# A change to a kernel

A Trainium2 kernel in raw Bass. Each change is traced through the code before it is run; then its result is given, and at the end why.

## The inputs

From the reference program:

~~~python
D_MODEL = 1024
BATCH = 1
SEQ = 2048
DEPTH = 1
DEC_BATCH = 1
DEC_SEQ = 64
PAST_LEN = 128
CHUNK = 64
HEAD_DIM = 64
MIX_WIDTH = D_MODEL
EPS = 1e-6
SCALE = HEAD_DIM ** -0.5
NEG = -1e30
A_HEADS = 8
A_LEFT_CHUNKS = 8
A_BAND = A_LEFT_CHUNKS + 1
A_CTX = A_LEFT_CHUNKS * CHUNK
MAX_REL = 128
A_WIDTH = A_HEADS * HEAD_DIM
B_HEADS = 8
B_KV_HEADS = 2
B_GROUP = B_HEADS // B_KV_HEADS
WINDOW = 128
B_LEFT_CHUNKS = WINDOW // CHUNK
B_BAND = B_LEFT_CHUNKS + 1
B_CTX = WINDOW
B_WIDTH = B_HEADS * HEAD_DIM
B_KV_WIDTH = B_KV_HEADS * HEAD_DIM
ROPE_THETA = 10000.0
IN_COLS = 3 * A_WIDTH + B_WIDTH + 2 * B_KV_WIDTH
IN_SPLITS = [A_WIDTH, 2 * A_WIDTH, 3 * A_WIDTH, 3 * A_WIDTH + B_WIDTH, 3 * A_WIDTH + B_WIDTH + B_KV_WIDTH]
D_FF = 2816
CONV_W = 3
kernel_name = "hybrid_chunkband_swa_sink_convffn_step"
_drawn_inputs = setup_inputs
def setup_inputs(seed: int = 0) -> dict:
    key = jax.random.key(seed)
    ks = jax.random.split(key, 21)
    def nrm(k, shape, scale=1.0):
        return scale * jax.random.normal(k, shape, jnp.float32)
    a_len = min(A_CTX, PAST_LEN)
    b_len = min(B_CTX, PAST_LEN)
    return {
        "x_prompt": nrm(ks[0], (BATCH, SEQ, D_MODEL)),
        "x_sample": nrm(ks[1], (DEC_BATCH, DEC_SEQ, D_MODEL)),
        "cache_a_k": nrm(ks[2], (DEPTH, DEC_BATCH, a_len, A_HEADS, HEAD_DIM)),
        "cache_a_v": nrm(ks[3], (DEPTH, DEC_BATCH, a_len, A_HEADS, HEAD_DIM)),
        "cache_b_k": nrm(ks[4], (DEPTH, DEC_BATCH, b_len, B_KV_HEADS, HEAD_DIM)),
        "cache_b_v": nrm(ks[5], (DEPTH, DEC_BATCH, b_len, B_KV_HEADS, HEAD_DIM)),
        "state_conv": nrm(ks[6], (DEPTH, DEC_BATCH, CONV_W - 1, D_FF)),
        "norm_attn": 1.0 + nrm(ks[7], (DEPTH, D_MODEL), 0.05),
        "w_in": nrm(ks[8], (DEPTH, D_MODEL, IN_COLS), D_MODEL ** -0.5),
        "q_norm_a": 1.0 + nrm(ks[9], (DEPTH, HEAD_DIM), 0.05),
        "k_norm_a": 1.0 + nrm(ks[10], (DEPTH, HEAD_DIM), 0.05),
        "rel_bias_a": nrm(ks[11], (DEPTH, A_HEADS, 2 * MAX_REL + 1), 0.1),
        "q_norm_b": 1.0 + nrm(ks[12], (DEPTH, HEAD_DIM), 0.05),
        "k_norm_b": 1.0 + nrm(ks[13], (DEPTH, HEAD_DIM), 0.05),
        "sinks_b": nrm(ks[14], (DEPTH, B_HEADS), 0.5),
        "w_out": nrm(ks[15], (DEPTH, MIX_WIDTH, D_MODEL), MIX_WIDTH ** -0.5),
        "norm_ffn": 1.0 + nrm(ks[16], (DEPTH, D_MODEL), 0.05),
        "w_gate_up": nrm(ks[17], (DEPTH, D_MODEL, 2 * D_FF), D_MODEL ** -0.5),
        "conv_w": nrm(ks[18], (DEPTH, CONV_W, D_FF), CONV_W ** -0.5),
        "conv_b": nrm(ks[19], (DEPTH, D_FF), 0.01),
        "w_down": nrm(ks[20], (DEPTH, D_FF, D_MODEL), D_FF ** -0.5),
    }
def setup_inputs(seed=0):
    import zlib
    import numpy as np
    out = dict(_drawn_inputs(seed))
    spreads = {}
    factors = {'q_norm_a': 8.0, 'rel_bias_a': 6.605, 'q_norm_b': 8.0, 'sinks_b': 64.0, 'conv_b': 8.0}
    for name, (base, spread) in spreads.items():
        noise = np.random.default_rng([zlib.crc32(name.encode()), seed]).standard_normal(out[name].shape)
        drawn = base * np.exp(spread * noise) if base else spread * noise
        out[name] = __import__('jax').numpy.asarray(drawn.astype(out[name].dtype))
    for name, factor in factors.items():
        out[name] = (out[name] * factor).astype(out[name].dtype)
    return out
~~~

## The kernel

This version passes the check below. Parts that the changes do not touch are left out, as marked.

~~~python
from contextlib import ExitStack
import concourse.bass as bass
from concourse import mybir
from concourse.alu_op_type import AluOpType as ALU
F32 = mybir.dt.float32
F32R = mybir.dt.float32r
BF16 = mybir.dt.bfloat16
ACT = mybir.ActivationFunctionType
AX = mybir.AxisListType
P = 128
D_MODEL = 1024
SEQ = 2048
DEC = 64
PAST = 128
TOKENS = SEQ + DEC
# ... lines 16 to 18 left out
HEADS = 8
# ... lines 20 to 24 left out
KD = D_MODEL // P
N_BLOCKS = 3
BLOCK = TOKENS // N_BLOCKS
KF = D_FF // P
SUBS = 2
SUB = BLOCK // SUBS
PASSES = ((0, 0), (0, 1), (1, 0))
ds = bass.ds
class Memory:
    def __init__(self, nc, ctx, stage, barrier=True):
        self.nc, self.ctx, self.stage, self.barrier, self.sems = nc, ctx, stage, barrier, []
        ctx.callback(self.clear)
    def clear(self):
        self.nc.clear_and_free_semaphores(self.sems)
        if self.barrier:
            self.nc.all_engine_barrier()
    def sbuf(self, name, shape, dtype=F32):
        return self.ctx.enter_context(self.nc.sbuf_tensor(f"{self.stage}_{name}", shape, dtype))
    def psum(self, name, shape, dtype=F32):
        return self.ctx.enter_context(self.nc.psum_tensor(f"{self.stage}_{name}", shape, dtype))
    def sem(self, name):
        self.sems.append(self.nc.alloc_semaphore(f"{self.stage}_{name}"))
        return self.sems[-1]
# ... lines 48 to 56 left out
PART_SIZES = (2, 4, 4, 4, 4, 4)
# ... lines 58 to 61 left out
class WeightSums:
    def __init__(self, m, pieces, w_quads, t_gu, t_dn, parts=None):
        self.nc, self.first, self.count = m.nc, pieces[0], pieces[1] - pieces[0]
        self.w_quads, self.t_gu, self.t_dn, self.list = w_quads, t_gu, t_dn, weight_pieces()
        self.parts = parts or [m.sbuf(f"quads{i}", [P, 2, 4, P], F32R) for i in range(3)]
        self.ld, self.st = ([m.sem(f"{n}{i}") for i in range(3)] for n in ("quads_ld", "w_st"))
        self.sum_ok, self.hi_ok, self.lo_ok = (m.sem(n) for n in ("wsum_ok", "whi_ok", "wlo_ok"))
    def load(self, n):
        at = n - self.first
        if at >= self.count:
            return
        if at > 2:
            self.nc.gpsimd.wait_ge(self.st[at % 3], 16 * (at // 3))
        self.nc.gpsimd.dma_start(self.parts[at % 3][:, 1].bitcast(F32), self.w_quads[n]).then_inc(self.ld[at % 3], 16)
# ... lines 76 to 104 left out
class Passed:
    def __init__(self, nc, ctx, w_quads, t_gu, t_dn):
        m = Memory(nc, ctx, "passed")
        self.prep = WeightSums(m, (PREPARED[0][0], PREPARED[1][1]), w_quads, t_gu, t_dn)
        with ExitStack() as before:
            self.last_operands = [before.enter_context(nc.sbuf_tensor(f"project_h1_{part}", [P, KD, P], F32R))[:] for part in ("hi", "lo")]
        self.raw = m.sbuf("raw", [P, HEADS + HEADS + 2, P])
        self.bias = m.sbuf("bias", [P, HEADS, 2 * P])
        self.far = m.sbuf("far", [P, HEADS, 2])
        self.ident = m.sbuf("ident", [P, P])
        self.raw0_ld, self.bias_ld, self.bias_sub, self.bias_set, self.last_st = (
            m.sem(n) for n in ("raw0_ld", "bias_ld", "bias_sub", "bias_set", "last_st"))
# ... lines 117 to 119 left out
def load_raw(eng, raw, q_a, k_a, qk_b, c, w, sem):
    by_heads = "f (a p) n -> p (f a) n"
    twice(eng, raw[:, 0:HEADS, 0:w], q_a[:, :, c:c + w].rearrange(by_heads, p=HEAD), sem)
    twice(eng, raw[:, HEADS:2 * HEADS, 0:w], k_a[:, :, c:c + w].rearrange(by_heads, p=HEAD), sem)
    twice(eng, raw[:, 2 * HEADS:, 0:w], qk_b[HEADS // 2:, :, c:c + w].rearrange(by_heads, p=HEAD), sem)
def project(nc, passed, x_tiles, x_rows, w_in, gains, gains_rope, rope_rows, ident, rel, q_a, k_a, qk_b, v_all, rel_rows):
    TILES = TOKENS // P + 1
# ... lines 127 to 129 left out
    COLS = 2304
    KP = 2
    PIECES = [(c, k) for c in range(NC) for k in range(0, KD, KP)]
    HA, HB = 16, 10
    with ExitStack() as ctx:
# ... lines 135 to 142 left out
        with ExitStack() as before:
            w_raw = before.enter_context(nc.sbuf_tensor("project_w_raw", [P, KD, COLS], F32))[:]
# ... lines 145 to 152 left out
        g_in = m.sbuf("g_in", [P, KD + 2])
# ... lines 154 to 170 left out
        const_ld, rope_ld, x_ld, xt_ld, cs_ld, rel_st = (
            m.sem(n) for n in ("const_ld", "rope_ld", "x_ld", "xt_ld", "cs_ld", "rel_st"))
        w_ld = [m.sem(f"w_ld{i}") for i in range(len(PIECES))]
        w_hi_ok, w_lo_ok = m.sem("w_hi_ok"), m.sem("w_lo_ok")
# ... lines 175 to 188 left out
        def _(sp):
            def load_x(t):
# ... lines 191 to 193 left out
                sp.dma_start(x_raw[:, :, 0:w], x_tiles[t, :, :, 0:w]).then_inc(x_ld, 16)
# ... lines 195 to 204 left out
            def load_w(n):
                c, k = PIECES[n]
                first, width = CHUNKS[c]
                sp.dma_start(raw_piece(n), w_in[:, KD * first + k * width:KD * first + (k + KP) * width].rearrange("p (a n) -> p a n", a=KP))\
                    .then_inc(w_ld[n], 16)
            def store_b(t):
                c0, w = place(t)
                sp.wait_ge(cpb_ok, 2 * (t + 1))
                sp.dma_start(qk_b[:, :, c0:c0 + w].rearrange("k p n -> p k n"), ot_b[:, :, 0:w])\
                    .then_inc(st_b if t + 1 < TILES else passed.last_st, 16)
            def store_a(t):
                c0, w = place(t)
                sp.wait_ge(cpa_ok, 2 * t + 1)
                sp.dma_start(q_a[:, :, c0:c0 + w].rearrange("k p n -> p k n"), ot_a[:, 0:4, 0:w])\
                    .then_inc(st_a if t + 1 < TILES else passed.last_st, 16)
                sp.wait_ge(cpa_ok, 2 * t + 2)
                sp.dma_start(k_a[:, :, c0:c0 + w].rearrange("k p n -> p k n"), ot_a[:, 4:8, 0:w])\
                    .then_inc(st_a if t + 1 < TILES else passed.last_st, 16)
            def store_v(t):
# ... lines 224 to 226 left out
                sp.dma_start(v_all[c0:c0 + w, :], v_sb[0:w, :])\
                    .then_inc(st_v if t + 1 < TILES else passed.last_st, 16)
            def load_attention():
# ... lines 230 to 233 left out
                sp.dma_start(passed.bias[:], bass.AP(rel_rows.tensor, P - 1, [[row - 1, P], [rel_rows.shape[2], HEADS], [1, 2 * P]]))\
                    .then_inc(passed.bias_ld, 16)
                sp.dma_start(passed.far[:], rel_rows[:, :, 0:2]).then_inc(passed.bias_ld, 16)
# ... lines 237 to 272 left out
        def _(pe):
            def chunk(t, c):
# ... lines 275 to 283 left out
                for k in range(KD):
                    if t == 0:
                        pe.wait_ge(w_lo_ok, c * KD + k + 1)
# ... lines 287 to 309 left out
            for t in range(TILES):
                chunk(t, QB)
                if t == 1:
                    pe.wait_ge(const_ld, 2 * 16)
# ... lines 314 to 326 left out
        def _(act):
# ... lines 328 to 340 left out
            def split_h(t):
                w = place(t)[1]
                act.wait_ge(x_ld, 16 * (t + 1))
# ... lines 344 to 346 left out
            def split_w(n):
                c, k = PIECES[n]
                first, width = CHUNKS[c]
                act.wait_ge(w_ld[n], 16)
                for i in range(KP):
                    nc.scalar.activation(w_hi[:, k + i, first:first + width], raw_piece(n)[:, i, :], ACT.Copy,
                                         scale=g_in[:, k + i:k + i + 1]).then_inc(w_hi_ok, 1)
# ... lines 354 to 367 left out
            def values(t, c, first, width, at):
                w = place(t)[1]
                if c == KV:
# ... lines 371 to 373 left out
                    else:
                        act.wait_ge(w_lo_ok, KP * len(PIECES))
# ... lines 376 to 394 left out
            nc.scalar.dma_start(g_in[:], gains).then_inc(const_ld, 16)
            nc.scalar.dma_start(ident_sb[:], ident).then_inc(const_ld, 16)
# ... lines 397 to 399 left out
            act.wait_ge(const_ld, 2 * 16)
# ... lines 401 to 435 left out
        def _(dve):
# ... lines 437 to 440 left out
            def low_w(n):
                c, k = PIECES[n]
                first, width = CHUNKS[c]
                for i in range(KP):
                    dve.wait_ge(w_hi_ok, KP * n + i + 1)
                    nc.vector.scalar_tensor_tensor(w_lo[:, k + i, first:first + width], raw_piece(n)[:, i, :],
                                                   g_in[:, k + i:k + i + 1],
                                                   w_hi[:, k + i, first:first + width].bitcast(F32), ALU.mult, ALU.subtract)\
                        .then_inc(w_lo_ok, 1)
# ... lines 450 to 547 left out
            dve.wait_ge(const_ld, 2 * 16)
            nc.vector.tensor_scalar(g_q[:], g_in[:, KD:KD + 1], SCALE, None, ALU.mult).then_inc(gains_ok, 1)
# ... lines 550 to 573 left out
            bias, far = passed.bias, passed.far
            dve.wait_ge(passed.bias_ld, 2 * 16)
            for h in range(HEADS):
                nc.vector.tensor_scalar(bias[:, h, :], bias[:, h, :], far[:, h, 0:1], None, ALU.subtract)\
                    .then_inc(passed.bias_sub, 1)
            dve.wait_ge(passed.bias_sub, HEADS)
            nc.vector.memset(bias[0:CHUNK, :, 2 * P - CHUNK:], NEG).then_inc(passed.bias_set, 1)
        @block.gpsimd
        def _(pool):
            pool.wait_ge(w_lo_ok, KP * len(PIECES))
# ... lines 584 to 590 stand in the diff
    FULL = 5
    NEAR = 2 * P
    HALF = FULL * P // 2
    KV_A, KV_B = HEADS, 2
    NKEY = KV_A + KV_B
    PAIRS_A, PAIRS_B = 4, 4
    T_BUFS = 6
    V_FEATURES = PAIRS_A * P + P
# ... lines 599 to 601 left out
    with ExitStack() as ctx:
        m = Memory(nc, ctx, "attend", barrier=False)
        v = m.sbuf("v", [P, TILES, V_FEATURES])
        keys = m.sbuf("keys", [P, NKEY, SEQ], F32R)
        raw, bias, ident_sb = passed.raw, passed.bias, passed.ident
        cache = m.sbuf("cache", [P, NKEY, P])
        raw_b = m.sbuf("raw_b", [P, HEADS, P])
        prep = passed.prep
# ... lines 610 to 628 left out
        ld, ld_b, const_ld, cache_ld = m.sem("ld"), m.sem("ld_b"), m.sem("const_ld"), m.sem("cache_ld")
# ... lines 630 to 633 left out
        s_ok, biased, max_ok, exp_ok, t_ok, t_act, t_dve, pv_ok, rden_ok, o_ok = (
            m.sem(n) for n in ("s_ok", "biased", "max_ok", "exp_ok", "t_ok", "t_act", "t_dve", "pv_ok", "rden_ok", "o_ok"))
        r_ok = m.sem("r_ok")
        o_st = [m.sem(f"o_st_{x}") for x in "ab"]
        def window(n, mixer):
            if n == TILES:
                return CACHE * P, 2 * P
            w = min(n + 1, FULL if mixer == "a" else 2)
            return (n + 1 - w) * P, w * P
        def first_tile(n, mixer):
            return window(n, mixer)[0] // P
# ... lines 645 to 648 left out
        def before(n, u, by=1):
# ... lines 650 to 654 left out
        def group_at(n, u, by=4):
            n, u = before(n, u, by)
# ... lines 657 to 661 left out
        def groups_before(n, u):
            return GROUPS * n + group_of(u)
# ... lines 664 to 682 left out
        block = ctx.enter_context(nc.Block())
        @block.sync
        def _(sp):
            by_heads = "f (a p) n -> p (f a) n"
            def load(n):
                c, w = place(n)
                load_raw(sp, raw, q_a, k_a, qk_b, c, w, ld)
                sp.dma_start(v[0:w, own_tile(n), :], v_all[c:c + w, :]).then_inc(ld, 16)
            def load_cache():
                twice(sp, cache[:, 0:KV_A, :], ka_cache.rearrange(by_heads, p=HEAD), cache_ld)
                twice(sp, cache[:, KV_A:, :], kb_cache.rearrange("(a p) n -> p a n", p=HEAD), cache_ld)
                sp.wait_ge(pv_ok, GROUPS * (FULL + 1))
                sp.dma_start(v[:, CACHE, 0:PAIRS_A * P], va_cache).then_inc(cache_ld, 16)
                sp.dma_start(v[:, CACHE, PAIRS_A * P:], vb_cache).then_inc(cache_ld, 16)
            def load_b(n):
                c, w = place(n)
                twice(sp, raw_b[:, :, 0:w], qk_b[0:PAIRS_B, :, c:c + w].rearrange(by_heads, p=HEAD), ld_b)
            def store(n, mixer):
                c, w = place(n)
                sp.wait_ge(o_ok, GROUPS * n + 2 * mixer + 2)
                half = slice(mixer * KD // 2, (mixer + 1) * KD // 2)
                sp.dma_start(oT[half, :, c:c + w].rearrange("k p n -> p k n"), o_t[mixer][:, :, 0:w])\
                    .then_inc(o_st[mixer], 16)
            load_b(0)
            sp.dma_start(v[:, 0, :], v_all[0:P, :]).then_inc(const_ld, 16)
            sp.wait_ge(passed.last_st, 4 * 16)
            for n in range(TILES):
                sp.wait_ge(lo_ok, 2 * (n + 1))
                load(n + 1)
                if n:
                    store(n - 1, 0)
                sp.wait_ge(lo_b_ok, n + 1)
                load_b(n + 1)
                if n:
# ... lines 717 to 722 stand in the diff
            for mixer in range(2):
                sp.wait_ge(o_st[mixer], 16 * (TILES + 1))
        @block.gpsimd
        def _(pool):
            for done, (out, value) in enumerate((
                    (mask_q[:], 0.0), (mask_k[:], 0.0),
                    (mask_q[0:1, CHUNK:], 1.0), (mask_q[32:33, 0:CHUNK], 1.0),
                    (mask_q[64:65, :], 1.0), (mask_q[96:97, :], 1.0),
# ... lines 731 to 774 left out
        def _(pe):
# ... lines 776 to 817 left out
            def values(n, g):
                k, c = last_unit(n, g), GROUPS * n + g
# ... lines 820 to 823 left out
                mixer = "a" if g < 2 else "b"
                tile, w = first_tile(n, mixer), window(n, mixer)[1] // P
# ... lines 826 to 839 left out
                last.then_inc(pv_ok, 1)
            pe.wait_ge(zero_ok, CLEARED)
            for n, u in steps:
# ... lines 843 to 845 left out
                if (n, u) == (0, 1):
                    pe.wait_ge(const_ld, 16)
# ... lines 848 to 851 left out
                if n or u > 1:
                    transposes(*before(n, u, 2))
            transposes(TILES, UNITS - 2)
            values(TILES, GROUPS - 2)
            transposes(TILES, UNITS - 1)
            values(TILES, GROUPS - 1)
        @block.scalar
        def _(act):
# ... lines 860 to 890 left out
            def copy_t(n, u):
                k = UNITS * n + u
                if k >= T_BUFS:
                    act.wait_ge(pv_ok, groups_before(*before(n, u, T_BUFS)) + 1)
# ... lines 895 to 897 left out
            def step(n, u):
# ... lines 899 to 902 left out
                if n or u > 1:
                    copy_t(*before(n, u, 2))
# ... lines 905 to 914 left out
            nc.scalar.dma_start(sink[:], sinks.rearrange("(a n) -> a n", a=1)).then_inc(sink_ld, 16)
            act.wait_ge(passed.raw0_ld, 6 * 16)
# ... lines 917 to 923 left out
        def _(dve):
# ... lines 925 to 931 left out
            def maxima(n, u):
                ps, _ = scores_of(n, u)
# ... lines 934 to 939 left out
            def invert(n, g):
                c = GROUPS * n + g
                dve.wait_ge(exp_ok, last_unit(n, g) + 1)
                if c > 1:
                    dve.wait_ge(pv_ok, c - 1)
                nc.vector.reciprocal(rden[c % 2][:], den[c % 2][:]).then_inc(rden_ok, 1)
            def copy_t(n, u):
                if is_whole(n, u):
                    k = UNITS * n + u
                    dve.wait_ge(pv_ok, groups_before(*before(n, u, T_BUFS)) + 1)
                    dve.wait_ge(t_ok, k + 1)
                    nc.vector.tensor_copy(prob_t[k % T_BUFS][:, 512:], t_fifth[:, 0:P]).then_inc(t_dve, 1)
            def copy_r(n, g):
                c = GROUPS * n + g
                dve.wait_ge(pv_ok, c + 1)
# ... lines 955 to 957 left out
            def divide(n, g):
                c, mixer = GROUPS * n + g, g // 2
                if n and g % 2 == 0:
                    dve.wait_ge(o_st[mixer], 16 * n)
                dve.wait_ge(r_ok, c + 1)
                out = o_t[mixer][:, 2 * (g % 2):2 * (g % 2) + 2, :].rearrange("p a n -> p (a n)")
# ... lines 964 to 986 left out
            dve.wait_ge(passed.bias_set, 1)
            for n, u in steps:
# ... lines 989 to 993 left out
                maxima(n, u)
                if group_at(n, u):
                    copy_r(*group_at(n, u))
                if n or u > 1:
                    copy_t(*before(n, u, 2))
                if group_at(n, u):
                    divide(*group_at(n, u))
            invert(TILES, GROUPS - 1)
# ... lines 1002 to 1015 stand in the diff
        self.w_ld = [m.sem(f"w_ld{s}") for s in range(RING)]
        self.raw_ld = [m.sem(f"raw_ld{s}") for s in range(RAW_RING)]
        self.h0_ld = {n: m.sem(f"h0_ld_{n}") for n in FIRST_ORDER[len(CARRIED):]}
        part = lambda n: self.work[:, n * BLOCK:(n + 1) * BLOCK]
        by_sub = lambda ap: ap.rearrange("p (a n) -> p a n", n=SUB)
        self.operands = lambda n: by_sub(self.work[:, n * BLOCK:(n + 2) * BLOCK])
        self.last_sq, self.last_t, self.last_r = part(1), by_sub(part(1)), by_sub(part(0))
        self.ssq, self.n_c, self.n_t, self.n_r = part(0), by_sub(part(1)), by_sub(part(2)), by_sub(part(3))
        self.h2, self.x_sq = [part(4), part(5), part(6)], part(7)
        self.stage = [self.operands(8), self.operands(10)]
        self.ones, self.g_in, self.g_x, self.eps = (self.small[:, i:j] for i, j in zip(SMALL, SMALL[1:]))
        self.p_raw, self.p_sum, self.s_all, self.y_raw = (self.operands(n) for n in (0, 2, 4, 6))
        self.c1, self.c2, self.sum2, self.sum3 = ([part(n)[:, j * SUB:(j + 1) * SUB] for j in range(2)] for n in (8, 9, 10, 11))
        self.carry, self.tail, self.state = (self.small[:, i * 2 * KF:(i + 1) * 2 * KF].rearrange("p (f n) -> p f n", n=2) for i in range(3))
        self.first_raw = {"A12": self.p_sum, "S1": self.s_all, "A22": self.y_raw, "S4": self.p_sum}
        flat = lambda first, count: self.big[:, first:first + count]
        self.o_hi, self.o_lo = (flat(i * KD * BLOCK, KD * BLOCK).rearrange("p (k n) -> p k n", n=BLOCK) for i in range(2))
        self.tiles = [flat(2 * KD * BLOCK + i * KD * P, KD * P).rearrange("p (k n) -> p k n", n=P) for i in range(4)]
        self.operand = {(n, lo): flat((2 * i + lo) * 2 * BLOCK, 2 * BLOCK).rearrange("p (k n) -> p k n", n=SUB)
                        for i, n in enumerate(CARRIED) for lo in range(2)}
        self.w = flat(4 * len(CARRIED) * BLOCK, 2 * RING * P)
# ... lines 1037 to 1043 stand in the diff
    NORMED = (None, (0, 2), (2, 5), (5, 8))
    SLOTS = 3
    with ExitStack() as ctx:
        m = Memory(nc, ctx, "combine")
        o_raw = [stage.rearrange("p k n -> p (k n)").rearrange("p (a n) -> p a n", a=2) for stage in kept.stage]
        o_hi = [m.sbuf("o_hi", [P, KD, BLOCK], F32R), kept.o_hi]
        o_lo = [m.sbuf("o_lo", [P, KD, BLOCK], F32R), kept.o_lo]
        x1 = [kept.x1, m.sbuf("x1", [P, KD, BLOCK])]
        x_sq = [kept.x_sq, m.sbuf("x_sq", [P, BLOCK])]
        ssq = [kept.ssq, m.sbuf("ssq", [P, BLOCK])]
        n_t, n_r, n_c = kept.n_t, kept.n_r, kept.n_c
        n_r2 = n_t
        h2 = kept.h2
        w_raw = [kept.w_raw[:, s * KD:(s + 1) * KD, :] for s in range(2)]
        w_hi, w_lo = kept.tiles[0:2], kept.tiles[2:4]
# ... lines 1059 to 1067 stand in the diff
        o_hi_ok, o_lo_ok = m.sem("o_hi_ok"), m.sem("o_lo_ok")
        eps_ok, gains_ok = m.sem("eps_ok"), m.sem("gains_ok")
        sq_ok, sum_ok, ms_ok = m.sem("sq_ok"), m.sem("sum_ok"), m.sem("ms_ok")
        ln_ok, r_ok, r2_ok, t_ok, c_ok = (m.sem(n) for n in ("ln_ok", "r_ok", "r2_ok", "t_ok", "c_ok"))
        h2_ok, x1_st = m.sem("h2_ok"), kept.x1_st
        first_ld = m.sem("first_ld")
        sums_ld, sums_st = ([m.sem(f"{n}{i}") for i in range(2)] for n in ("sums_ld", "sums_st"))
        sums_ok = m.sem("sums_ok")
        h2_st = [m.sem(f"h2_st{i}") for i in range(SLOTS)]
        steps = [(b, i) for b in range(N_BLOCKS) for i in range(PAIRS)]
# ... lines 1078 to 1080 left out
        lower = [quads[:, i * 2 * BLOCK:(i + 1) * 2 * BLOCK].bitcast(F32).rearrange("p (k n) -> p k n", n=SUB) for i in range(2)]
        first_stage = {"A11": kept.stage[0], "S3": kept.stage[1], "S2": lower[0]}
        def half_raw(n):
            return o_raw[n // 2 % 2][:].rearrange("p a n -> p (a n)")[:, n % 2 * BLOCK:(n % 2 + 1) * BLOCK].rearrange("p (a n) -> p a n", a=2)
# ... lines 1085 to 1087 left out
            for s in range(SLOTS):
                last = [k for k in rows if k % SLOTS == s]
                if last:
                    eng.wait_ge(h2_st[s], 16 * (max(last) // SLOTS + 1))
        block = ctx.enter_context(nc.Block())
        @block.sync
        def _(sp):
            def cols(b):
# ... lines 1096 to 1103 stand in the diff
                sp.wait_ge(o_lo_ok, 2 * KD + 2 * (n - 1) if n > 1 else 2 * (KD - PAIRS + 2 * n + 2))
                sp.dma_start(o_raw[n % 2][:], oT[2 * q:2 * q + 2, :, cols(b)].rearrange("k p n -> p k n"))\
# ... lines 1106 to 1113 stand in the diff
                part = slice(2 * c, 2 * c + 2)
                sp.dma_start(x1[b % 2][:, part, :], xT[part, :, cols(b)].rearrange("k p n -> p k n")).then_inc(x_ld[c], 16)
            def store_x1(b, i):
                for s in range(2):
                    for j in range(SUBS):
                        sp.wait_ge(x1_ok[s][j], PAIRS * b + i + 1)
                part = slice(2 * i, 2 * i + 2)
                sp.dma_start(x1T[part, :, cols(b)].rearrange("k p n -> p k n"), x1[b % 2][:, part, :]).then_inc(x1_st, 16)
            def store_h2(b, k):
                n = KD * b + k
                sp.wait_ge(h2_ok, n + 1)
                sp.dma_start(h2T[k, :, cols(b)], h2_at(b, k)).then_inc(h2_st[n % SLOTS], 16)
            def pass_on(b, i):
                if b == 0 or i == 0:
                    return
                for k in range(*NORMED[i]):
                    store_h2(b - 1, k)
                if b < LAST:
# ... lines 1132 to 1143 stand in the diff
            for b, i in steps:
                g = PAIRS * b + i
                if (b, i) != steps[-1]:
                    load_w(g + 1)
                if (b, i) == (LAST, 2):
                    sp.wait_ge(c_ok, LAST)
                    stored(sp, range(HALF_K, KD))
                    sp.dma_start(kept.first_raw["A12"], h2T[HALF_K:KD, :, 0:SUB].rearrange("k p n -> p k n")).then_inc(kept.h0_ld["A12"], 16)
                if b < LAST:
                    load_o(b + 1, i)
                if b or i:
                    store_x1(*((b, i - 1) if i else (b - 1, PAIRS - 1)))
                    pass_on(*((b, i - 1) if i else (b - 1, PAIRS - 1)))
                if b == 0:
                    load_x(1, i)
                if (b, i) == (LAST, 0):
                    sp.wait_ge(o_lo_ok, (N_BLOCKS + 1) * KD)
                    stored(sp, range(HALF_K))
                    sp.dma_start(first_stage["A11"], h2T[0:HALF_K, :, 0:SUB].rearrange("k p n -> p k n")).then_inc(first_ld, 16)
                if (b, i) == (LAST, 1):
                    sp.wait_ge(z_ok[1][1], PAIRS * LAST)
                    sp.dma_start(kept.weights(1).bitcast(F32), t_gu[0][2]).then_inc(kept.w_ld[4], 16)
            for s in range(2):
                sp.wait_ge(w_lo_ok[s], PAIRS * N_BLOCKS)
                sp.dma_start(kept.w_raw[:, s * HALF_K:(s + 1) * HALF_K, :], w_gu[0, 0][:, s * HALF_K:(s + 1) * HALF_K, :])\
                    .then_inc(kept.raw_ld[s * HALF_K], 16)
            pass_on(LAST, PAIRS - 1)
            sp.wait_ge(z_ok[0][1], PAIRS * N_BLOCKS)
            sp.dma_start(kept.weights(2).bitcast(F32), t_gu[0][1]).then_inc(kept.w_ld[8], 16)
            store_x1(LAST, PAIRS - 1)
# ... lines 1174 to 1176 left out
            sp.dma_start(kept.first_raw["S1"], h_sums[0, 0]).then_inc(kept.h0_ld["S1"], 16)
        @block.tensor
        def _(pe):
            def pair(b, i):
                g = b * PAIRS + i
                begin = isinstance(i, int) and b == 0
                order = [(s, j) for j in range(SUBS) for s in range(2)] if begin else [(s, j) for s in range(2) for j in range(SUBS)]
                for s, j in order:
                    if j == 0:
                        pe.wait_ge(w_lo_ok[s], g + 1)
# ... lines 1187 to 1190 left out
                    if begin and s == 0:
                        ready = lambda k: pe.wait_ge(o_lo_ok, KD * j + k + 1)
                    elif isinstance(i, int) and s == j == 0:
                        ready = lambda k: pe.wait_ge(o_lo_ok, KD * (b + 1) + k + 1)
# ... lines 1195 to 1197 left out
            def mean_square(b):
# ... lines 1199 to 1201 left out
                for j in range(SUBS):
                    last = nc.tensor.matmul(ms[:, j, 0:SUB], ones_sb[:], ssq[b % 2][:, j * SUB:(j + 1) * SUB],
                                            start=True, stop=True)
                last.then_inc(ms_ok, 1)
            for b in range(N_BLOCKS):
                pair(b, 0)
                if b == 1:
                    pe.wait_ge(const_ld, 32)
                if b:
                    mean_square(b - 1)
                with pe.Fori(1, PAIRS) as i:
                    pair(b, i)
        @block.scalar
        def _(act):
            nc.scalar.preload_act_table_set("natural_log_exp_and_others")
            def split_hi(s, g):
                act.wait_ge(w_ld[s], 16 * (g + 1))
                if g:
                    act.wait_ge(z_ok[s][1], g)
                nc.scalar.activation(w_hi[s][:], w_raw[s][:], ACT.Copy).then_inc(w_hi_ok[s], 1)
            def split_half(k, j):
                n = PAIRS * j + k // 2
                act.wait_ge(half_ld[n % PAIRS], 16 * (j + 1))
                nc.scalar.activation(o_hi[0][:, k, j * SUB:(j + 1) * SUB], half_raw(n)[:, k % 2, :], ACT.Copy).then_inc(o_hi_ok, 1)
            def split_o(b, k):
                n = PAIRS * (b - 1) + k // 2
                if b > 1:
                    act.wait_ge(z_ok[1][1], PAIRS * (b - 1))
                act.wait_ge(o_ld[n % 2], 16 * (n // 2 + 1))
                nc.scalar.activation(o_hi[b % 2][:, k, :], o_raw[n % 2][:, k % 2, :], ACT.Copy).then_inc(o_hi_ok, 1)
            def square(b, k):
                for j in range(SUBS):
                    act.wait_ge(x1_ok[k % 2][j], PAIRS * b + k // 2 + 1)
# ... lines 1235 to 1243 left out
                nc.scalar.activation(out[:], x1[b % 2][:, k, :], ACT.Square).then_inc(sq_ok, 1)
# ... lines 1245 to 1253 left out
            def split_first(name):
                act.wait_ge(z_ok[1][1], PAIRS * LAST)
# ... lines 1256 to 1270 left out
            for b, i in steps:
                for s in range(2):
                    if (b, i) != steps[-1]:
                        split_hi(s, PAIRS * b + i + 1)
# ... lines 1275 to 1277 left out
                    if (b, i, s) != (LAST, PAIRS - 1, 1):
# ... lines 1279 to 1287 left out
                    if (b, i, s) == (LAST, PAIRS - 1, 0):
                        act.wait_ge(kept.raw_ld[0], 16)
                        nc.scalar.activation(kept.weights(0)[:, 0], kept.w_raw[:, 0:HALF_K, :], ACT.Copy).then_inc(kept.w_hi_ok, 1)
        @block.vector
        def _(dve):
            def split_lo(s, g):
                dve.wait_ge(w_hi_ok[s], g + 1)
                nc.vector.tensor_tensor(w_lo[s][:], w_raw[s][:], w_hi[s][:].bitcast(F32), ALU.subtract)\
                    .then_inc(w_lo_ok[s], 1)
            def split_half(k, j):
                part = slice(j * SUB, (j + 1) * SUB)
                dve.wait_ge(o_hi_ok, j * KD + k + 1)
                nc.vector.tensor_tensor(o_lo[0][:, k, part], half_raw(PAIRS * j + k // 2)[:, k % 2, :],
                                        o_hi[0][:, k, part].bitcast(F32), ALU.subtract).then_inc(o_lo_ok, 1)
            def split_o(b, k):
                n = PAIRS * (b - 1) + k // 2
                dve.wait_ge(o_hi_ok, (b + 1) * KD + k + 1)
                nc.vector.tensor_tensor(o_lo[b % 2][:, k, :], o_raw[n % 2][:, k % 2, :],
                                        o_hi[b % 2][:, k, :].bitcast(F32), ALU.subtract).then_inc(o_lo_ok, 1)
            def add(b, i, s, j):
                if j == 0:
                    dve.wait_ge(x_ld[i], 16 * (b + 1))
                dve.wait_ge(z_ok[s][j], b * PAIRS + i + 1)
                part = x1[b % 2][:, 2 * i + s, j * SUB:(j + 1) * SUB]
# ... lines 1312 to 1329 left out
            def normed(b, k):
# ... lines 1331 to 1333 left out
                nc.vector.scalar_tensor_tensor(h2_at(b, k), x1[b % 2][:, k, :], g_x[:, k:k + 1],
# ... lines 1335 to 1364 left out
            dve.wait_ge(const_ld, 32)
            nc.vector.tensor_scalar(g_x[:], g_in[:], -0.5, None, ALU.mult).then_inc(gains_ok, 1)
            dve.wait_ge(gains_ok, 1)
            dve.wait_ge(eps_ok, 1)
            for b, i in steps:
                for s in range(2):
# ... lines 1371 to 1397 left out
                    if (b, i, s) == (LAST, PAIRS - 1, 0):
                        dve.wait_ge(kept.w_hi_ok, 1)
                        nc.vector.tensor_tensor(kept.weights(0)[:, 1], kept.w_raw[:, 0:HALF_K, :],
                                                kept.weights(0)[:, 0].bitcast(F32), ALU.subtract).then_inc(kept.w_lo_ok, 1)
        @block.gpsimd
        def _(pool):
            def first_sums():
                stored(pool, range(KD))
                for i, low in enumerate(lower):
                    pool.dma_start(low, h2T[i * HALF_K:(i + 1) * HALF_K, :, SUB:BLOCK].rearrange("k p n -> p k n")).then_inc(sums_ld[i], 16)
                pool.wait_ge(sums_ok, 2)
                pool.dma_start(h_sums[0, 0], lower[1]).then_inc(sums_st[0], 16)
                pool.wait_ge(sums_ok, 4)
                pool.dma_start(h_sums[0, 3], kept.stage[0]).then_inc(sums_st[1], 16)
# ... lines 1412 to 1419 left out
SMALL = (0, P, P + KD, P + 2 * KD, P + 2 * KD + 1)
CARRIED = ("A11", "S3", "S2")
RING = 24
RAW_RING = 16
# ... lines 1424 to 1427 left out
H_STAGE = {"A11": 0, "S2": 1, "S3": 2, "A12": 3, "S1": 0, "A22": 1, "S4": 3}
H_ORDER = ("A11", "S2", "S3", "A12", "S1", "A22", "S4")
# ... lines 1430 to 1432 left out
def ffn_schedule():
# ... lines 1434 to 1440 left out
    def group(kind, b, p, i):
        half = PART_SIZES[p] // 2
# ... lines 1443 to 1477 left out
def ffn(nc, kept, h2T, h_sums, x1T, w_gu, w_dn, t_gu, t_dn, conv, state, yT, gate_prompt, gate_sample):
# ... lines 1479 to 1546 left out
        due, after = {}, -1
# ... lines 1548 to 1566 left out
    with ExitStack() as ctx:
        m = Memory(nc, ctx, "ffn", barrier=False)
# ... lines 1569 to 1573 left out
        acc, w, w_raw = kept.x1, kept.w, kept.w_raw
# ... lines 1575 to 1584 left out
        const_ld, state_ld, y_st, gate_st = (m.sem(n) for n in ("const_ld", "state_ld", "y_st", "gate_st"))
# ... lines 1586 to 1591 left out
        raw_ld, w_ld = kept.raw_ld, kept.w_ld
        p_ld, p_st, p_sum_ok = m.sem("p_ld"), m.sem("p_st"), m.sem("p_sum_ok")
        w_hi_ok, w_lo_ok, h_hi_ok, h_lo_ok = kept.w_hi_ok, kept.w_lo_ok, kept.h_hi_ok, kept.h_lo_ok
# ... lines 1595 to 1622 left out
        def old_users(eng, u):
            b, k = divmod(u, Y_UNITS)
            before = [g for g in dn_groups if (groups[g]["b"], groups[g]["p"]) < (b, 0 if k < 2 else (k + 1) // 2)]
            if before:
                eng.wait_ge(prod_ok, at[(before[-1], 3)] + 1)
# ... lines 1628 to 1660 left out
        def _(sp):
            sp.dma_start(first_raw["A22"], h2T[HK:KD, :, T2].rearrange("k p n -> p k n")).then_inc(h0_ld["A22"], 16)
            for c in sorted(range(len(products)), key=lambda c: c - RAW_LEAD * is_plain(c)):
# ... lines 1664 to 1667 left out
                gu, half = it["kind"] == "gu", it["nk"]
                if is_plain(c):
# ... lines 1670 to 1672 left out
                    stage, _, old = raw_spots[c]
                    if old >= 0:
                        sp.wait_ge(w_lo_ok, old + 1)
                    sp.dma_start(raw(c), src).then_inc(raw_ld[stage], 16)
                    continue
                spot, _, old = spots[c]
# ... lines 1679 to 1682 left out
                if is_joint(g):
                    sp.dma_start(joint(c).bitcast(F32), t_dn[it["p"]][it["i"]]).then_inc(w_ld[spot], 16)
                else:
                    src = (t_gu[it["f"]] if gu else t_dn[it["p"]][it["i"]])[SUM_OF[q]]
                    sp.dma_start(weights(c).bitcast(F32), src).then_inc(w_ld[spot], 16)
        @block.gpsimd
        def _(pool):
            def sums(b):
                pool.wait_ge(h_lo_ok, HK * len(OPERANDS) * b)
                for k in range(HK):
                    n = HK * (b - 1) + k
                    pool.wait_ge(p_sum_ok, 4 * n)
                    for half in range(2):
                        pool.dma_start(p_raw[:, half, :], h2T[k + HK * half, :, b * BLOCK:(b + 1) * BLOCK]).then_inc(p_ld, 16)
# ... lines 1697 to 1708 left out
                    pool.dma_start(h_sums[b, :, :, k, :].rearrange("q p n -> p q n"), p_sum[:]).then_inc(p_st, 16)
            def load_h(b, name):
                before = [n for n in H_ORDER[:H_ORDER.index(name)] if H_STAGE[n] == H_STAGE[name]]
                if before:
                    pool.wait_ge(h_lo_ok, h_done(b, before[-1], HK - 1))
# ... lines 1714 to 1727 left out
            def load_acc(b, i):
# ... lines 1729 to 1731 left out
                pool.dma_start(acc[:, rows, :], x1T[rows, :, b * BLOCK:(b + 1) * BLOCK].rearrange("k p n -> p k n")).then_inc(acc_ld[i], 16)
# ... lines 1733 to 1741 left out
            pool.dma_start(conv_sb[:], conv).then_inc(const_ld, 16)
            pool.wait_ge(h_lo_ok, h_done(0, "A12", HK - 1))
            pool.dma_start(first_raw["S4"], h_sums[0, 3]).then_inc(h0_ld["S4"], 16)
            for k in range(KD):
                pool.wait_ge(last_h2, k + 1)
                pool.dma_start(h2T[k, :, LAST * BLOCK:], acc[:, k, :]).then_inc(last_st[k // 2], 16)
# ... lines 1748 to 1785 left out
        def _(pe):
# ... lines 1787 to 1803 left out
            for c, (g, q) in enumerate(products):
# ... lines 1805 to 1809 left out
                if is_plain(c):
                    pe.wait_ge(w_lo_ok, plain_before(c) + 1)
                else:
                    pe.wait_ge(w_ld[spots[c][0]], 16 * spots[c][1])
# ... lines 1814 to 1832 left out
        def _(act):
# ... lines 1834 to 1903 left out
            for c, (g, q) in enumerate(products):
# ... lines 1905 to 1911 left out
                if c == 2:
                    act.wait_ge(const_ld, 16)
# ... lines 1914 to 1942 left out
        def _(dve):
# ... lines 1944 to 1947 left out
            def low_w(c):
                dve.wait_ge(w_hi_ok, plain_before(c) + 1)
                nc.vector.tensor_tensor(weights(c)[:, 1], raw(c), weights(c)[:, 0].bitcast(F32),
                                        ALU.subtract).then_inc(w_lo_ok, 1)
# ... lines 1952 to 1988 left out
            def second_half(g):
# ... lines 1990 to 2007 left out
                nc.vector.tensor_scalar(carry[:, it["f"], :], gate[:, BLOCK:H + BLOCK], 1.0, None, ALU.mult).then_inc(carry_ok, 1)
# ... lines 2009 to 2079 left out
            def work(c):
# ... lines 2081 to 2084 left out
                if c == 2:
                    dve.wait_ge(const_ld, 16)
# ... lines 2087 to 2146 left out
            for c, (g, q) in enumerate(products):
# ... lines 2148 to 2150 left out
                if swapped:
                    evict(*products[c + 1], c + 1)
                work(c)
def encoder_step(nc, a):
    scratch = {name: nc.dram_tensor(f"{name}_scratch", shape, F32, kind="Internal").ap()
               for name, shape in (("q_a", (4, P, TOKENS)), ("rel_rows", (P, HEADS, 3 * P)), ("oT", (KD, P, TOKENS)),
                                   ("x1T", (KD, P, TOKENS)), ("h2T", (KD, P, TOKENS)))}
    t_gu = nc.dram_tensor("t_gu_scratch", (D_FF // P, 4, P, 2, KD // 2, P), F32, kind="Internal").ap()
# ... lines 2159 to 2174 stand in the diff
def kernel(**inputs):
    import numpy as np
    import concourse.bacc as bacc
    from concourse.bass_utils import run_bass_kernel_spmd
    x = {name: np.asarray(value) for name, value in inputs.items()}
    def tiles(w):
        k, n = w.shape
        return w.reshape(k // P, P, n // P, P).transpose(2, 1, 0, 3)
# ... lines 2183 to 2193 left out
    def head_pairs(w):
        return w.reshape(w.shape[0], 2, HEADS // 2, HEAD).transpose(0, 2, 1, 3).reshape(w.shape[0], -1)
# ... lines 2196 to 2207 left out
    arrays = dict(
        xT=np.concatenate([x["x_prompt"][0], x["x_sample"][0]]).T.reshape(KD, P, TOKENS),
# ... lines 2210 to 2215 left out
        all_ones=np.full((P, P), 1 / D_MODEL), ident=np.eye(P),
        ka_cache=x["cache_a_k"].reshape(PAST, width).T.reshape(-1, P, PAST),
        kb_cache=x["cache_b_k"].reshape(PAST, P).T,
        va_cache=x["cache_a_v"].reshape(PAST, width), vb_cache=x["cache_b_v"].reshape(PAST, P),
        rel=np.concatenate([np.repeat(rel[:, :1], MAX_REL - 1, 1), rel], 1),
        sinks=x["sinks_b"].reshape(2, HEADS // 2).T.reshape(-1),
        w_o=tiles(paired_rows(x["w_out"][0])).reshape(KD // 2, 2, P, KD, P), gains_ffn=cols(x["norm_ffn"]),
        w_gu=np.stack([tiles(gate), tiles(up)], 1),
# ... lines 2224 to 2227 left out
    returned = dict(k_a=(4, P, TOKENS), qk_b=(5, P, TOKENS), v_all=(TOKENS, 5 * P), yT=(KD, P, TOKENS),
                    gate_prompt=(P, KF, 2), gate_sample=(P, KF, 2))
    nc = bacc.Bacc("TRN2", target_bir_lowering=False, num_devices=1)
    arrays = {name: np.ascontiguousarray(value, dtype=np.float32) for name, value in arrays.items()}
    drams = {name: nc.dram_tensor(name, value.shape, F32, kind="ExternalInput").ap() for name, value in arrays.items()}
    drams |= {name: nc.dram_tensor(name, shape, F32, kind="ExternalOutput").ap() for name, shape in returned.items()}
# ... lines 2234 to 2236 left out
    k_a, k_b = got["k_a"].reshape(width, TOKENS).T, got["qk_b"][4].T
    v_a, v_b = got["v_all"][:, :width], got["v_all"][:, width:]
    last_a, last_b = slice(SEQ - 8 * CHUNK, SEQ), slice(SEQ - 2 * CHUNK, SEQ)
    heads = lambda t, rows: t[rows].reshape(1, 1, -1, t.shape[1] // HEAD, HEAD)
    conv_rows = lambda t: t.transpose(2, 1, 0).reshape(1, 1, 2, D_FF)
    sample = slice(SEQ, TOKENS)
    return tuple(np.ascontiguousarray(t) for t in (
        y[None, :SEQ], y[None, SEQ:],
        heads(k_a, last_a), heads(v_a, last_a), heads(k_b, last_b), heads(v_b, last_b),
        conv_rows(got["gate_prompt"]),
        heads(k_a, sample), heads(v_a, sample), heads(k_b, sample), heads(v_b, sample),
        conv_rows(got["gate_sample"])))
~~~

## The check

Each version is built for the chip and then run in the instruction-level simulator with its race detector on. The run must end, and the outputs must be finite and agree with the reference within bounds. A version can fail by a data race, a semaphore race, a deadlock, NaN or inf, wrong values, a read of memory that it has not written, or a refusal by the build. The simulator fills memory that was never written with NaN and refuses most reads of bytes that still belong to an earlier tile.

## Change 1, to the kernel above

~~~diff
--- before.py
+++ after.py
@@ -584,7 +584,7 @@
             prep.begin()
             for n in range(*PREPARED[0]):
                 prep.piece(n)
-def attend(nc, passed, q_a, k_a, qk_b, v_all, ka_cache, kb_cache, va_cache, vb_cache, sinks, oT):
+def attend(nc, passed, ahead, q_a, k_a, qk_b, v_all, ka_cache, kb_cache, va_cache, vb_cache, sinks, oT, w_o, gains, all_ones):
     TILES = SEQ // P
     UNITS, A_UNITS = 12, HEADS
     GROUPS = 4
@@ -717,6 +717,10 @@
                     store(n - 1, 1)
                 if n == CACHE_TILE - 1:
                     load_cache()
+            sp.wait_ge(pv_ok, GROUPS * TILES)
+            for mixer in range(2):
+                sp.wait_ge(o_st[mixer], 16 * (TILES - 1))
+            ahead.load(sp, oT, w_o, gains, all_ones)
             for n in (TILES - 1, TILES):
                 for mixer in range(2):
                     store(n, mixer)
@@ -1002,14 +1006,31 @@
             for g in (GROUPS - 2, GROUPS - 1):
                 copy_r(TILES, g)
                 divide(TILES, g)
+def carried(sbuf):
+    return (sbuf("x1", [P, KD, BLOCK]), sbuf("work", [P, 12 * BLOCK]), sbuf("w_raw", [P, RAW_RING, P]),
+            sbuf("small", [P, SMALL[-1]]), sbuf("big", [P, 2 * KD * BLOCK + 4 * KD * P], F32R))
+class Ahead:
+    def __init__(self, nc):
+        with ExitStack() as before:
+            _, self.work, self.w_raw, self.small, _ = carried(
+                lambda name, shape, dtype=F32: before.enter_context(nc.sbuf_tensor(f"ahead_{name}", shape, dtype)))
+        m = Memory(nc, ExitStack(), "ahead")
+        self.half_ld, self.w_ld = [m.sem(f"half_ld{q}") for q in range(KD // 2)], [m.sem(f"w_ld{s}") for s in range(2)]
+        self.const_ld = m.sem("const_ld")
+        self.sems = m.sems
+    def load(self, sp, oT, w_o, gains, all_ones):
+        half = lambda q: self.work[:, (8 + q) * BLOCK:(9 + q) * BLOCK].rearrange("p (a n) -> p a n", a=2)
+        for q in range(KD // 2):
+            sp.dma_start(half(q), oT[2 * q:2 * q + 2, :, 0:SUB].rearrange("k p n -> p k n")).then_inc(self.half_ld[q], 16)
+            if q == 0:
+                for s in range(2):
+                    sp.dma_start(self.w_raw[:, s * KD:(s + 1) * KD, :], w_o[0, s]).then_inc(self.w_ld[s], 16)
+        sp.dma_start(self.small[:, SMALL[1]:SMALL[2]], gains).then_inc(self.const_ld, 16)
+        sp.dma_start(self.small[:, SMALL[0]:SMALL[1]], all_ones).then_inc(self.const_ld, 16)
 class Carry:
     def __init__(self, nc, ctx):
         m = Memory(nc, ctx, "carry")
-        self.big = m.sbuf("big", [P, 2 * KD * BLOCK + 4 * KD * P], F32R)
-        self.x1 = m.sbuf("x1", [P, KD, BLOCK])
-        self.w_raw = m.sbuf("w_raw", [P, RAW_RING, P])
-        self.work = m.sbuf("work", [P, 12 * BLOCK])
-        self.small = m.sbuf("small", [P, SMALL[-1]])
+        self.x1, self.work, self.w_raw, self.small, self.big = carried(m.sbuf)
         self.ms = m.psum("ms", [P, SUBS, 512])
         self.x1_st, self.h_hi_ok, self.h_lo_ok, self.w_hi_ok, self.w_lo_ok = (
             m.sem(n) for n in ("x1_st", "h_hi_ok", "h_lo_ok", "w_hi_ok", "w_lo_ok"))
@@ -1037,7 +1058,7 @@
         self.y_lo = by_sub(flat(4 * len(CARRIED) * BLOCK + 2 * RING * P, BLOCK))
     def weights(self, c):
         return self.w[:, 8 * P * c:8 * P * (c + 1)].rearrange("p (a k n) -> p a k n", a=2, n=P)
-def combine(nc, kept, oT, xT, w_o, gains, all_ones, x1T, h2T, h_sums, w_gu,
+def combine(nc, kept, ahead, oT, xT, w_o, x1T, h2T, h_sums, w_gu,
             prep_range, w_quads, t_gu, t_dn):
     PAIRS = KD // 2
     LAST = N_BLOCKS - 1
@@ -1059,9 +1080,9 @@
         g_in, g_x, eps, ones_sb = kept.g_in, kept.g_x, kept.eps, kept.ones
         z = [[m.psum(f"z{s}{i}", [P, 512]) for i in range(2)] for s in range(2)]
         ms = kept.ms
-        const_ld = m.sem("const_ld")
-        o_ld, w_ld = ([m.sem(f"{n}{i}") for i in range(2)] for n in ("o_ld", "w_ld"))
-        x_ld, half_ld = ([m.sem(f"{n}{c}") for c in range(PAIRS)] for n in ("x_ld", "half_ld"))
+        const_ld, w_ld, half_ld = ahead.const_ld, ahead.w_ld, ahead.half_ld
+        m.sems += ahead.sems
+        o_ld, x_ld = [m.sem(f"o_ld{i}") for i in range(2)], [m.sem(f"x_ld{c}") for c in range(PAIRS)]
         w_hi_ok, w_lo_ok = ([m.sem(f"{n}{s}") for s in range(2)] for n in ("w_hi_ok", "w_lo_ok"))
         z_ok = [[m.sem(f"z_ok{s}{i}") for i in range(2)] for s in range(2)]
         x1_ok = [[m.sem(f"x1_ok{s}{i}") for i in range(2)] for s in range(2)]
@@ -1096,8 +1117,7 @@
                 return slice(b * BLOCK, (b + 1) * BLOCK)
             def load_w(g):
                 for s in range(2):
-                    if g:
-                        sp.wait_ge(w_lo_ok[s], g)
+                    sp.wait_ge(w_lo_ok[s], g)
                     sp.dma_start(w_raw[s][:], w_o[g % PAIRS, s]).then_inc(w_ld[s], 16)
             def load_o(b, q):
                 n = PAIRS * (b - 1) + q
@@ -1106,8 +1126,7 @@
                     .then_inc(o_ld[n % 2], 16)
             def load_half(q, j):
                 n = PAIRS * j + q
-                if j:
-                    sp.wait_ge(o_lo_ok, 2 * (n - PAIRS + 1))
+                sp.wait_ge(o_lo_ok, 2 * (n - PAIRS + 1))
                 cols = slice(j * SUB, (j + 1) * SUB)
                 sp.dma_start(half_raw(n), oT[2 * q:2 * q + 2, :, cols].rearrange("k p n -> p k n")).then_inc(half_ld[n % PAIRS], 16)
             def load_x(b, c):
@@ -1132,12 +1151,6 @@
                     sp.wait_ge(x1_st, 16 * PAIRS * b)
                     for c in (i - 1,) if i < PAIRS - 1 else (i - 1, i):
                         load_x(b + 1, c)
-            load_half(0, 0)
-            load_w(0)
-            for q in range(1, PAIRS):
-                load_half(q, 0)
-            sp.dma_start(g_in[:], gains).then_inc(const_ld, 16)
-            sp.dma_start(ones_sb[:], all_ones).then_inc(const_ld, 16)
             for q in range(PAIRS):
                 load_half(q, 1)
                 load_x(0, q)
@@ -2159,16 +2172,17 @@
     t_dn = [nc.dram_tensor(f"t_dn{p}_scratch", (KD // 2, P, 2, 1, 4, P) if size == 2 else (KD // 2, 4, P, 2, size // 2, P), F32, kind="Internal").ap()
             for p, size in enumerate(PART_SIZES)]
     h_sums = nc.dram_tensor("h_sums_scratch", (N_BLOCKS, 4, P, KD // 2, SUB), F32, kind="Internal").ap()
+    ahead = Ahead(nc)
     passing = ExitStack()
     passed = Passed(nc, passing, a["w_quads"], t_gu, t_dn)
     project(nc, passed, a["x_tiles"], a["x_rows"], a["w_in"], a["gains_in"], a["gains_rope"], a["rope_rows"], a["ident"], a["rel"],
             scratch["q_a"], a["k_a"], a["qk_b"], a["v_all"], scratch["rel_rows"])
-    attend(nc, passed, scratch["q_a"], a["k_a"], a["qk_b"], a["v_all"], a["ka_cache"], a["kb_cache"], a["va_cache"],
-           a["vb_cache"], a["sinks"], scratch["oT"])
+    attend(nc, passed, ahead, scratch["q_a"], a["k_a"], a["qk_b"], a["v_all"], a["ka_cache"], a["kb_cache"], a["va_cache"],
+           a["vb_cache"], a["sinks"], scratch["oT"], a["w_o"], a["gains_ffn"], a["all_ones"])
     passing.close()
     with ExitStack() as ctx:
         kept = Carry(nc, ctx)
-        combine(nc, kept, scratch["oT"], a["xT"], a["w_o"], a["gains_ffn"], a["all_ones"], scratch["x1T"], scratch["h2T"],
+        combine(nc, kept, ahead, scratch["oT"], a["xT"], a["w_o"], scratch["x1T"], scratch["h2T"],
                 h_sums, a["w_gu"], PREPARED[2], a["w_quads"], t_gu, t_dn)
         ffn(nc, kept, scratch["h2T"], h_sums, scratch["x1T"], a["w_gu"], a["w_dn"], t_gu, t_dn, a["conv"], a["state"],
             a["yT"], a["gate_prompt"], a["gate_sample"])
~~~

### Trace

1. The diff, in order.
 - `attend` gains `ahead`, `w_o`, `gains`, `all_ones`.
 - The tail of its sync queue gains waits on `pv_ok` and `o_st`, then `ahead.load`.
 - `carried` fixes an allocation order: x1, work, w_raw, small, big.
 - `Ahead` takes addresses from it and seven semaphores: `half_ld` x4, `w_ld` x2, `const_ld`.
 - `Carry` allocates through `carried`, so `big` moves from first to last.
 - `combine` takes its semaphores from `ahead` and adds them to `m.sems`.
 - `load_w` and `load_half` lose their conditions on `g` and `j`.
 - The first loads in `combine` go.
 - `encoder_step` builds `Ahead` before `Passed`.

2. Addresses, in bytes per partition. BLOCK = 2112/3 = 704 and SUB = 352.
 - x1 takes 8*704*4 = 22528, so work runs from 22528 for 33792, to 56320.
 - w_raw takes 16*128*4 = 8192, to 64512.
 - small is 145 floats, 580 bytes, to 65092.
 - The halves use work parts 8 to 11, beginning at 22528 + 8*2816 = 45056 and ending at 56320.
 - All early writes therefore lie in 45056..65092. `Ahead` and `Carry` are each allocated when no other printed SBUF tensor is live, in the same order, so the addresses agree.

3. What does `attend` keep there?
 - `Passed` holds three parts of 4096 (12288), raw 18*128*4 = 9216 (to 21504), bias 8192 (to 29696), far 64 and ident 512 (to 30272).
 - `v` is the first tensor of `attend`: 16 slots of 640*4 = 2560, from 30272 to 71232.
 - The early region falls wholly in `v`, slots 5 (43072..45632) to 13 (63552..66112). Padding of a few bytes would not move it outside. `keys`, `cache` and the rest lie above.

4. Are slots 5 to 13 dead at the load? `last.then_inc(pv_ok, 1)` fires once per group, four per tile, and the added wait is `GROUPS * TILES` = 64, so all values of tiles 0 to 15 are complete. Tile 15 has window (11, 5): slots 11 to 15, all read by then. Remaining is tile 16, with window `CACHE * P, 2 * P`. CACHE is defined in left-out lines, but `load_cache` fills it after pv_ok >= 24, when tiles 0 to 5 are done; tile 6 reads slots 2 to 6, so only slots 0 and 1 are free. A two-slot window with the own tile as second therefore fits slots 0 and 1, bytes 30272..35392, below 45056. PE matmuls complete in program order, as the Trainium skill's TensorE page states, so count 64 covers every earlier read.

5. Can an old DMA into `v` still be in flight there? Loads of slots 5 to 13 were needed by the values counted in pv_ok, hence landed. The last load, for tile 16, goes to its own slot outside the region.

6. Is oT complete in columns 0:352? The tiles concerned are 0, 1 and 2. `store` increments `o_st[mixer]` by 16, and after the loop stores 0 to 14 are issued: 15*16 = 240. The added wait is 16*(16-1) = 240 for both mixers, the full count with no later store issued. All eight feature rows are covered by the two mixers. The skill's DMA page says that the full increment means landed data.

7. Does the new pv_ok wait deadlock? Stores 15 and 16 now come after it.
 - `divide(15, 0)` and `divide(15, 2)` wait for o_st 240, met by stores issued in the trip n = 15.
 - `divide(16, 0)` waits for 256 and would need store 15. It stands behind `copy_r(16, 0)`, which needs pv_ok 65, past 64.
 - PE needs, for values(15, 3), the tile 16 load of raw; it and that of raw_b are issued in trip 15, and the cache load earlier.
 Nothing before count 64 depends on the delayed stores. The wait ends.

8. Do the loaded bytes match what `combine` reads? `half_raw(q)` for q = 0..3 picks o_raw[q//2], half q%2; stages are operands(8) and operands(10), so parts 8, 9, 10, 11, equal to `(8 + q) * BLOCK`. The shape is [P, 2, 352] from rows 2q, 2q+1. `w_raw[:, s * KD:(s + 1) * KD]` equals the views there, source `w_o[0, s]`. gains go to SMALL[1]:SMALL[2] = 128:136, which is `g_in`; all_ones go to 0:128, which is `ones`. All match the removed loads.

9. Counts in `combine`.
 - `split_half(k, 0)` waits for half_ld 16, and j = 1 for 32, as before.
 - `load_half(q, 1)` waits for o_lo_ok 2(q+1): 2, 4, 6, 8, unchanged.
 - `load_w` is called with g+1 from 1 up, so dropping `if g` changes nothing; the first wait is w_lo_ok 1.
 - `split_hi(s, 0)` waits for w_ld 16 and const_ld reaches 32 from two DMAs. Every consumer wait stays.

10. Are the ahead semaphores cleared while in flight? `attend` clears only its own, `passing.close()` those of `passed`. `Memory(nc, ExitStack(), "ahead")` registers a callback on a stack that is never closed, and ExitStack does not call callbacks on deletion. `m.sems += ahead.sems` hands them to the clear of `combine`, after its users. One clear, no double free. The seven names are new; DMAs crossing the barrier stay tracked by them.

11. Does moving `big` expose anything? x1 now starts at 0, above old prep parts and raw. `combine` begins after the barrier in `passed`'s clear, and the prep semaphores are cleared there; the lines finishing prep stores are left out. All views in `Carry` go by name. The total size is the same, and big starts at a multiple of four.

12. `Ahead.work` is sliced after its stack closes, while `last_operands` took `[:]` inside its stack. Whether the builder minds a late slice is not shown; the address was fixed at allocation. The new operands are plain HBM-to-SBUF and F32, legal on the sync queue.

13. Forecast: the riskiest new access is the early DMA over `v` slots 5 to 13, closed by `sp.wait_ge(pv_ok, GROUPS * TILES)` together with tile 16 living in slots 0 and 1. No fault is found; the leftover doubt is the late slice and the left-out CACHE lines. A pass is expected.

Verdict before the run: it passes the check (chance of passing: 83 in 100).

### Result

The version read memory that it had not written, or went out of bounds.

~~~text
RuntimeError: Attempt to read data for sbuf tensor carry_work (id: 91) accessed memory that's potentially conflicting with
  - ahead_work (line 1016, 
~~~

## Trying a fix

The message, cut after "line 1016,", refuses a read through carry_work of bytes that still belong to ahead_work, whose allocation stands at line 1016. `Ahead.load` writes parts 8 to 11 through `self.work`, while `Carry` allocates a second tensor on the same bytes with `carried(m.sbuf)`. Then `split_half(0, 0)` waits for `half_ld` and reads `o_raw`, a view of carry_work. Addresses and counts agree, but ownership does not pass from one tensor to the other. `w_raw` and `small` have the same slip: weights, gains and ones are loaded through ahead tensors and read through carry ones. A repair has to read through the tensors that were loaded. Doing so in `Carry` moves every derived view at once and keeps the early loads and the reserved space.

~~~diff
--- before.py
+++ after.py
@@ -1030,6 +1030,8 @@
 class Carry:
     def __init__(self, nc, ctx):
+        ctx, ahead = ctx
         m = Memory(nc, ctx, "carry")
-        self.x1, self.work, self.w_raw, self.small, self.big = carried(m.sbuf)
+        self.x1, _, _, _, self.big = carried(m.sbuf)
+        self.work, self.w_raw, self.small = ahead.work, ahead.w_raw, ahead.small
         self.ms = m.psum("ms", [P, SUBS, 512])
         self.x1_st, self.h_hi_ok, self.h_lo_ok, self.w_hi_ok, self.w_lo_ok = (
@@ -2182,5 +2184,5 @@
     passing.close()
     with ExitStack() as ctx:
-        kept = Carry(nc, ctx)
+        kept = Carry(nc, (ctx, ahead))
         combine(nc, kept, ahead, scratch["oT"], a["xT"], a["w_o"], scratch["x1T"], scratch["h2T"],
                 h_sums, a["w_gu"], PREPARED[2], a["w_quads"], t_gu, t_dn)
~~~

All later views of `work`, `w_raw` and `small` now use the tensors that `Ahead.load` writes, so the read meets its own bytes. `carried(m.sbuf)` still reserves the same space, with no new count or byte. Use after the allocating stack closes has precedent in `last_operands`, and the early writes already ran that way. The remaining risk is a race or a further ownership conflict that the first refusal hid; it looks small beside the direct cure. Chance of passing: 84 in 100.

The patched version passed the check.

The run confirms that reads through the tensors that were loaded are accepted; the patched version was not run on a chip. By the printed allocation order both names cover the same bytes, so the patch only quiets the check: waits, DMAs and addresses stay as they were. It gives up no part of the change. The message names no instruction, so `split_half(0, 0)` as the reader is likely, not shown. The parts for `w_raw` and `small` were not tested alone.

## Why change 1 failed

The rule that decides the case is the check's own: most reads of bytes that still belong to an earlier tensor are refused, even at the intended address. Before the change, `load_half(q, 0)`, `load_w(0)` and the two constant loads wrote through views of `Carry`, the same tensors that `combine` read. By the printed allocation order a chip would read the same bytes, so only the checker objects; that is not run.

The trace in hindsight. Step 8 went wrong. It matched `half(q)` with `half_raw(q)` by part number, shape and source, and took equal addresses as enough for its "All match the removed loads". It did not ask under which tensor the bytes were written, and the removed loads wrote through the tensors of `Carry`. Step 11 came nearest with "All views in `Carry` go by name", but that name is not the writer's: `Carry` passes `m.sbuf` to `carried`, while `Ahead` passes a function that names its tensors `f"ahead_{name}"`. Those two calls, with the removed `load_half(q, 0)` and the check's sentence on bytes that belong to an earlier tile, showed the refusal before the run.

Step 12 doubted the late slice instead. The patched version still slices `self.work` after its stack has closed, so that doubt was unfounded. The recounted numbers hold: `v` from 30272 to 71232, slots 5 to 13, `pv_ok` 64, `o_st` 240, and the half-load counts. Step 13's choice of riskiest access, the write over `v`, was sound as a hazard analysis but was not where the check failed; its "No fault is found" and the expected pass fell with step 8.

To carry over. When a load is moved ahead of its stage and goes through a second tensor placed at the same address, check that the later reads use the handle that the write used, since this simulator refuses most such reads even where the addresses agree.
